# A change to a kernel

A Trainium2 kernel in Tile. Each change is traced through the code before it is run; then its result is given, and at the end why.

## The inputs

From the reference program:

~~~python
D_MODEL = 2048
BATCH = 1
SEQ = 256
DEPTH = 2
GRID_W = 64
CTX_LEN = 256
N_EVEN = (DEPTH + 1) // 2
N_ODD = DEPTH // 2
CONV_W = 3 * D_MODEL // 4
CONV_K = 31
SSM_W = D_MODEL // 4
SSM_P = 16
SSM_G = SSM_W // SSM_P
SSM_N = 64
EVEN_IN = 2 * CONV_W + SSM_W
EVEN_MIX = CONV_W + SSM_W
SGU_W = D_MODEL
SGU_CHUNK = 128
SGU_HEADS = 8
SGU_HD = SGU_W // SGU_HEADS
D_FF = 2 * D_MODEL
RMS_EPS = 1e-6
LN_EPS = 1e-5
kernel_name = 'hybrid_conv_s5_sgu_dit_block'
_first_inputs = setup_inputs
_narrow_inputs = setup_inputs
~~~

The reference program's inputs, by name, type and shape:

~~~text
x: float32 [1, 256, 2048]
c: float32 [1, 2048]
ctx: float32 [1, 256, 2048]
c_ctx: float32 [2048]
ada_w: float32 [2, 2048, 12288]
ada_b: float32 [2, 12288]
norm_g: float32 [2, 2, 2048]
final_g: float32 [2048]
e_w_in: float32 [1, 2048, 3584]
e_conv_w: float32 [1, 31, 1536]
e_conv_b: float32 [1, 1536]
e_ln_g: float32 [1, 1536]
e_ln_b: float32 [1, 1536]
s5_a_re: float32 [1, 2, 32, 64]
s5_a_im: float32 [1, 2, 32, 64]
s5_log_step: float32 [1, 2, 32]
s5_b_re: float32 [1, 2, 32, 64, 16]
s5_b_im: float32 [1, 2, 32, 64, 16]
s5_c_re: float32 [1, 2, 32, 16, 64]
s5_c_im: float32 [1, 2, 32, 16, 64]
s5_d: float32 [1, 512]
s5_glu_w: float32 [1, 512, 512]
s5_glu_b: float32 [1, 512]
e_w_out: float32 [1, 2048, 2048]
o_w_in: float32 [1, 2048, 4096]
o_ln_g: float32 [1, 2048]
o_ln_b: float32 [1, 2048]
o_sgu_w: float32 [1, 8, 128, 128]
o_sgu_b: float32 [1, 8, 128]
o_w_out: float32 [1, 2048, 2048]
f_w_in: float32 [2, 2048, 8192]
f_conv_w: float32 [2, 3, 3, 8192]
f_conv_b: float32 [2, 8192]
f_w_out: float32 [2, 4096, 2048]
~~~

## The kernel

This version passes the check below. Parts that the changes do not touch are left out, as marked.

~~~python
from contextlib import ExitStack
import numpy as np
import concourse.bass as bass
import concourse.tile as tile
from concourse import mybir
F32 = mybir.dt.float32
F32R = mybir.dt.float32r
I32 = mybir.dt.int32
AF = mybir.ActivationFunctionType
OP = mybir.AluOpType
PSUM = bass.MemoryType.PSUM
D = 2048
KT = D // 128
CW = 1536
CT = CW // 128
MAGIC = 12582912.0
AHEAD = 250
RAW = 4
EARLY = 4
RAWS = 2
NT = 2
AH0 = (0, 100, 50)
CH = ((0, 4), (4, 4), (8, 4), (12, 4))
ORDER = (6, 4, 5)
RC = {0: 3.0, 6: 2.5, 4: 2.5, 5: 2.5}
RS = {4: 2.0, 5: 2.0, 7: 0.4, 8: 2.2}
LD = 160
NB = LD // 2
PE1 = 3
PE2 = 1000000000
PE3 = 4
PE0 = 4
PE4 = 1000000000
ADA_G = 0
PE5 = 2
AHEAD2 = 200
HOLD = 5
HP1 = 30
HP2 = 100
HP3 = 100
HP4 = 1000
PF = 0.62
PO = 0.0
ADA_E = {6: 2.0, 4: 1.2, 5: 1.2}
ADA_C = 0.6
ADA_EO = 1.6
ADA_F0 = [((0.3, 0.48), (0.0, 0.44)), (0.0, 1.0)]
ADA_B = (0, 4, 0)
ADA_O1 = (0.0, 0.8)
ADA_O2 = (0.0, 0.7)
ADA_F1 = [((0.0, 0.54), (0.0, 0.5)), (0.0, 0.0)]
TWO_PI = 6.283185307179586
class Builder:
    def __init__(self, tc, A, out, ctx):
        self.tc, self.nc, self.A, self.out, self.ctx = tc, tc.nc, A, out, ctx
        e = ctx.enter_context
        self.cp = e(tc.tile_pool(name="cp", bufs=1))
        self.wp = e(tc.tile_pool(name="wp", bufs=1))
        self.xp = e(tc.tile_pool(name="xp", bufs=1))
        self.sp = e(tc.tile_pool(name="sp", bufs=2))
        self.dp = e(tc.tile_pool(name="dp", bufs=2, space=bass.MemoryType.DRAM))
        self.pp = e(tc.tile_pool(name="pp", bufs=1, space=PSUM))
        self.bg = []
        self.credit = 0.0
        self.pq = []
        self.cv = []
        self.ccredit = 0.0
        self.split_n = 0
        self.pool_every = 4
        self.ahead = AHEAD
    def const(self, name, shape, src=None, dtype=F32, eng=None):
        t = self.cp.tile(shape, dtype, name=name)
        if src is not None:
            (eng or self.nc.scalar).dma_start(t, src)
        return t
    def small(self, name, shape, dtype=F32, bufs=2):
        return self.sp.tile(shape, dtype, name=name, tag=name, bufs=bufs)
    def tmp(self, name, shape, dtype=F32):
        return self.tmpp.tile(shape, dtype, name=name, tag=name)
    def mm_bank(self):
        return self.pp.tile([128, 512], F32, name="mm", tag="mm", bufs=4)
    def tp_bank(self):
        return self.pp.tile([128, 512], F32, name="tp", tag="tp", bufs=2)
    def ms_bank(self):
        return self.pp.tile([128, 512], F32, name="ms", tag="ms", bufs=1)
    def ad_bank(self):
        return self.pp.tile([128, 512], F32, name="ad", tag="ad", bufs=1)
    def later(self, fns, cost):
        self.bg += [(cost, f) for f in fns]
    def pump(self, budget):
        self.credit = min(self.credit, 0.0) + budget
        while self.bg and self.credit > 0:
            c, f = self.bg.pop(0)
            self.credit -= c
            f()
    def cpump(self, budget):
        self.ccredit = min(self.ccredit, 0.0) + budget
        while self.cv and self.ccredit > 0:
            c, f = self.cv.pop(0)
            self.ccredit -= c
            f()
    def drain(self):
        while self.bg:
            self.bg.pop(0)[1]()
        self.credit = 0.0
    def split(self, hi, lo, raw):
        nc = self.nc
        nc.scalar.activation(hi, raw, AF.Copy)
        self.split_n += 1
        eng = nc.gpsimd if self.split_n % self.pool_every == 0 else nc.vector
        eng.tensor_sub(lo, raw, hi.bitcast(F32))
    def mm3(self, ps, xh, xl, wh, wl, first, last):
        nc = self.nc
        nc.tensor.matmul(ps, xh, wh, start=first, stop=False)
        nc.tensor.matmul(ps, xh, wl, start=False, stop=False)
        nc.tensor.matmul(ps, xl, wh, start=False, stop=last)
    def groups(self, wap, gs, toks, qs, ada=(0.0, 0.0), rate=None, crate=0.0, width=2, order=None, hold=0,
               hfs=(0, 1)):
        nc = self.nc
        ps = {g: [self.mm_bank() for _ in range(width)] for g in gs}
        steps = len(qs) * len(gs) * len(hfs)
        c0, c1 = 1024 * hfs[0], 1024 * hfs[-1] + 1024
        done = 0
        if order is None:
            order = [(qi, g) for qi in range(len(qs)) for g in gs]
        for qi, g in order:
            q, k0 = qs[qi]
            tq = toks[q] if isinstance(toks, dict) else toks
            if True:
                raw = self.wp.tile([128, 2048], F32, name="raw", tag="raw", bufs=RAW)
                with self.tc.high_priority(self.ahead):
                    nc.sync.dma_start(raw[:, c0:c1], wap[g, q, :, c0:c1])
                for hf in hfs:
                    hi = self.wp.tile([128, 2, 512], F32R, name="hi", tag="hi", bufs=3)
                    lo = self.wp.tile([128, 2, 512], F32R, name="lo", tag="lo", bufs=3)
                    with self.tc.high_priority(self.ahead):
                        self.split(hi.rearrange("p a n -> p (a n)"), lo.rearrange("p a n -> p (a n)"),
                                   raw[:, hf * 1024:(hf + 1) * 1024])
                    for i, (xh, xl, tsl) in enumerate(tq):
                        for a in range(2):
                            kt = k0 + hf * 2 + a
                            self.mm3(ps[g][i], xh[:, kt, tsl], xl[:, kt, tsl], hi[:, a], lo[:, a],
                                     qi == 0 and hf == hfs[0] and a == 0,
                                     qi == len(qs) - 1 and hf == hfs[-1] and a == 1)
                    done += 1
                    if self.pq:
                        self.pq.pop(0)()
                    self.pump(rate if rate is not None else
                              sum(c for c, _ in self.bg) / (steps - done + 1))
                    self.cpump(crate)
                    for k in range(2):
                        if done <= steps - hold:
                            self.ada_pump(0.5 * ada[k], k)
        return ps
    def ada_setup(self, pe, dve):
        self.ada_q = [[i for lv in pe for i in self.ada_items(*lv)], [i for lv in dve for i in self.ada_items_v(*lv)]]
        self.ada_v = dve
        self.ada_credit = [0.0, 0.0]
        self.ada_T = {}
        self.ada_row = {}
    def ada_items(self, l, v):
        nc = self.nc
        st = {}
        def slab(kt):
            def f():
                if kt == 0:
                    st["ps"] = self.ad_bank()
                raw = self.wp.tile([128, 2048], F32, name="raw", tag="raw", bufs=RAW)
                nc.sync.dma_start(raw, self.A["ada_w"][l, v, kt])
                for j in range(4):
                    nc.tensor.matmul(st["ps"][32 * j:32 * j + 32, :], self.cst[:, kt],
                                     raw[:, 512 * j:512 * j + 512], start=kt == 0, stop=kt == KT - 1,
                                     tile_position=(0, 32 * j))
            return f
        def fin():
            acc = self.small("wk", [128, 512], bufs=4)
            nc.sync.dma_start(acc, self.A["ada_b"][l, v])
            nc.vector.tensor_add(acc, st["ps"], acc)
            if v in (2, 5):
                self.gate_out(l, v, acc)
                return
            tp = self.tp_bank()
            for b in range(4):
                nc.tensor.transpose(tp[:, 128 * b:128 * b + 128], acc[:, 128 * b:128 * b + 128], self.ident)
            t = self.cp.tile([128, 2, 16], F32, name=f"adaT{l}{v}")
            src = tp.rearrange("p (b j s r) -> p s j b r", b=4, j=4, s=2, r=16)[:, :, :, :, 0]
            for s in range(2):
                nc.vector.tensor_copy(t[:, s].rearrange("p (j b) -> p j b", j=4), src[:, s])
            self.ada_T[l, v] = t
        return [(1.0, slab(k)) for k in range(KT)] + [(0.0, fin)]
    def ada_items_v(self, l, v):
        nc = self.nc
        st = {}
        def open_():
            acc = st["acc"] = self.yp.tile([128, D], F32, name="adacc", tag="adacc", bufs=1)
            nc.gpsimd.memset(acc, 0.0)
            nc.sync.dma_start(acc[0:1], self.A["ada_r"][l, v])
        def slab(i):
            kt, c = i // 2, slice(1024 * (i % 2), 1024 * (i % 2) + 1024)
            def f():
                if i == 0:
                    open_()
                raw = self.yp.tile([128, 1024], F32, name="rawa", tag="rawa", bufs=2)
                nc.sync.dma_start(raw, self.A["ada_w"][l, v, kt, :, c])
                a = st["acc"][:, c]
                nc.vector.scalar_tensor_tensor(a, raw, self.cst[:, kt, 0:1], a, op0=OP.mult, op1=OP.add)
            return f
        def fin():
            acc = st["acc"]
            ps = self.ms_bank()
            for j in range(4):
                nc.tensor.matmul(ps[32 * j:32 * j + 32, :], self.ones[:, :32], acc[:, 512 * j:512 * j + 512],
                                 start=True, stop=True, tile_position=(0, 32 * j))
            x = self.small("wk", [128, 512], bufs=4)
            nc.scalar.activation(x, ps, AF.Copy)
            if v in (2, 5):
                self.gate_out(l, v, x)
                return
            tp = self.tp_bank()
            for b in range(4):
                nc.tensor.transpose(tp[:, 128 * b:128 * b + 128], x[:, 128 * b:128 * b + 128], self.ident)
            t = self.cp.tile([128, 1, 16], F32, name=f"adaT{l}{v}")
            nc.vector.tensor_copy(t[:, 0].rearrange("p (j b) -> p j b", j=4),
                                  tp.rearrange("p (b j r) -> p j b r", b=4, j=4)[:, :, :, 0])
            self.ada_T[l, v] = t
        return [(0.5, slab(k)) for k in range(2 * KT)] + [(0.5, lambda: None), (0.0, fin)]
    def ada_pump(self, n, k=0):
        q = self.ada_q[k]
        self.ada_credit[k] = min(self.ada_credit[k] + n, max(n, 4.0))
        while q and self.ada_credit[k] >= q[0][0]:
            c, f = q[0]
            q.pop(0)
            f()
            self.ada_credit[k] -= c
    def ada_until(self, table, key):
        q = self.ada_q[key in self.ada_v]
        while key not in table:
            q.pop(0)[1]()
    def gate_out(self, l, v, x):
        d = self.ada_row[l, v] = self.dp.tile([4, 512], F32, name="rowd", tag="rowd")
        self.nc.sync.dma_start(d, x[0:128:32])
    def gate_row(self, l, v):
        self.ada_until(self.ada_row, (l, v))
        row = self.hp.tile([128, D], F32, name="grow", tag="grow")
        for j in range(4):
            self.nc.sync.dma_start(row[:, 512 * j:512 * j + 512],
                                   self.ada_row[l, v][j:j + 1].to_broadcast([128, 512]))
        return row
    def mod_vecs(self, l, which, s=0):
        self.ada_until(self.ada_T, (l, 3 * which))
        self.ada_until(self.ada_T, (l, 3 * which + 1))
        sh, sc = self.ada_T[l, 3 * which], self.ada_T[l, 3 * which + 1]
        gs = self.small("gs", [128, 16])
        self.nc.vector.scalar_tensor_tensor(gs, sc[:, s], 1.0, self.ng[:, l, which], op0=OP.add, op1=OP.mult)
        return gs, sh[:, s]
    def rsqrt(self, v, w, tag, pool=None):
        nc = self.nc
        pool = pool or self.sp
        def tl(n, dtype=F32):
            return pool.tile([128, w], dtype, name=tag + n, tag=tag + n)
# ... lines 261 to 273 left out
    def ssq_rms(self, ssq, n, tag):
        V = self.nc.vector
# ... lines 276 to 296 left out
    def square_sum(self, src, acc):
        j = self.small("junk", [128, 512], mybir.dt.bfloat16, bufs=1)
        self.nc.scalar.activation(j, src, AF.Square, accum_out=acc)
    def norm_mod(self, h, ssq, l, which, xh, xl):
        nc = self.nc
        gs, sh = self.mod_vecs(l, which)
        with self.tc.high_priority(HP2):
            r = self.ssq_rms(ssq, D, "rn")
        for kc in range(4):
            k = slice(4 * kc, 4 * kc + 4)
            with self.tc.high_priority(HP3 if kc < 1 else HP4):
                self.norm_chunk(4 * kc, 4, [h[:, 0], h[:, 1]], r, gs[:, k], sh[:, k], xh[:, k], xl[:, k])
    def norm_chunk(self, k0, nk, rows, r, gs, sh, xh, xl):
        nc = self.nc
        xr = []
        for t in range(2):
            x = self.small("wk", [128, 512], bufs=4)[:, :128 * nk]
            src = rows[t][:, 128 * k0:128 * (k0 + nk)]
            if t:
                nc.scalar.activation(x, src, AF.Copy, scale=r[:, t:t + 1])
            else:
                nc.vector.tensor_scalar(x, src, r[:, t:t + 1], None, op0=OP.mult)
            xr.append(x)
        for b2 in range(nk // 2):
            tp = self.transposed(xr, 2 * b2)
            for a in range(2):
                kt = b2 * 2 + a
                self.mod_split(xh[:, kt], xl[:, kt], tp[:, a * 256:a * 256 + 256], gs, sh, kt)
    def transposed(self, z, b):
        tp = self.tp_bank()
        for a in range(2):
            for t in range(2):
                c0 = (b + a) * 128
                self.nc.tensor.transpose(tp[:, a * 256 + t * 128:a * 256 + t * 128 + 128], z[t][:, c0:c0 + 128],
                                         self.ident)
        return tp
    def mod_split(self, xh, xl, src, gs, sh, kt):
        nc = self.nc
        nc.scalar.activation(xh, src, AF.Identity, scale=gs[:, kt:kt + 1], bias=sh[:, kt:kt + 1])
        m = self.small("modr", [128, 256])
        if kt % 2:
            nc.scalar.activation(m, src, AF.Identity, scale=gs[:, kt:kt + 1], bias=sh[:, kt:kt + 1])
        else:
            nc.vector.tensor_scalar(m, src, gs[:, kt:kt + 1], sh[:, kt:kt + 1], op0=OP.mult, op1=OP.add)
        nc.vector.tensor_sub(xl, m, xh.bitcast(F32))
    def residual(self, h, ps, g, row, ssq, fg=None):
        nc = self.nc
        c = slice(512 * g, 512 * g + 512)
        for t in range(2):
            m = self.small("wk", [128, 512], bufs=4)
            nc.vector.tensor_mul(m, ps[t], row[:, c])
            nc.vector.tensor_add(h[:, t, c], h[:, t, c], m)
            if ssq is not None:
                self.square_sum(h[:, t, c], ssq[:, t, g:g + 1])
            if fg is not None:
                nc.vector.tensor_mul(h[:, t, c], h[:, t, c], fg[g])
    def out_proj(self, wap, h, row, ah, al, qs, ssq, ada, rate=None, lag=False, fg=None):
        toks = [(ah, al, slice(0, 128)), (ah, al, slice(128, 256))]
        n = len(qs)
        plan = [([0, 1], [(q, g) for g in (0, 1) for q in range(n - 1)] + [(n - 1, 0), (n - 1, 1)])] if lag else \
            [([g], None) for g in (0, 1)]
        for gs, order in plan + [([2], None), ([3], None)]:
            ps = self.groups(wap, gs, toks, qs, ada, rate, order=order, hold=HOLD if gs == [3] else 0)
            for g in gs:
                with self.tc.high_priority(HP1):
                    self.residual(h, ps[g], g, row, ssq, fg)
    def xpair(self):
        return (self.xp.tile([128, KT, 256], F32R, name="xh", tag="xh"),
                self.xp.tile([128, KT, 256], F32R, name="xl", tag="xl"))
    def setup(self):
        nc, A = self.nc, self.A
        self.cT = self.const("cT", [128, 2, 16], A["cT"], eng=nc.sync)
        self.ident = self.const("ident", [128, 128], A["ident"])
        self.ng = self.const("ng", [128, 2, 2, 16], A["norm_g"])
        self.ones = self.cp.tile([128, 128], F32, name="ones")
        nc.gpsimd.memset(self.ones, 1.0)
        sil = self.small("sil", [128, 2, 16], bufs=1)
        nc.scalar.activation(sil, self.cT, AF.Silu)
        self.cst = self.cp.tile([128, 16, 32], F32, name="cst")
        for s in range(2):
            nc.vector.tensor_copy(self.cst[:, :, 16 * s:16 * s + 16],
                                  sil[:, s, :, None].to_broadcast([128, 16, 16]))
        self.ada_setup([(0, 2), (0, 3), (0, 4), (0, 5)], [(1, 1), (1, 0), (1, 2), (1, 4), (1, 3), (1, 5)])
    def row_rms(self, rows, tag):
        ssq = self.small(tag, [128, 2, 4], bufs=1)
        for t in range(2):
            for g in range(4):
                self.square_sum(rows[t][:, 512 * g:512 * g + 512], ssq[:, t, g:g + 1])
        return self.ssq_rms(ssq, D, tag + "r")
    def ada0_items(self, k0, nk):
        nc = self.nc
        st = {}
        n, no = 128 * nk, 8 // nk
        def slab(s):
            def f():
                if s == 0:
                    st["ps"] = self.ad_bank()
                if s % 3:
                    raw = self.wp.tile([128, 2048], F32, name="raw", tag="raw", bufs=RAW)
                else:
                    raw = self.startp.tile([128, 2048], F32, name="raws", tag="raws", bufs=RAWS)
                nc.sync.dma_start(raw, self.A[f"ada0_w{nk}"][k0 // nk, s])
                for o in range(no):
                    for w in range(2):
                        j = 2 * w + o % 2
                        c = (w * no + o) * n
                        nc.tensor.matmul(st["ps"][32 * j:32 * j + 32, :n], self.cst[:, no * s + o],
                                         raw[:, c:c + n], start=s == 0 and o < 2,
                                         stop=s == 16 // no - 1 and o >= no - 2, tile_position=(0, 32 * j))
            return f
        def fin():
            kc, h = k0 // 4, k0 % 4
            acc = self.small("wk", [128, 512], bufs=4)
            nc.scalar.dma_start(acc[:, :n], self.A["ada0_b"][kc, :, 128 * h:128 * h + n])
            nc.vector.tensor_add(acc[:, :n], st["ps"][:, :n], acc[:, :n])
            tp = self.tp_bank()
            for b in range(nk):
                nc.tensor.transpose(tp[:, 128 * b:128 * b + 128], acc[:, 128 * b:128 * b + 128], self.ident)
            if h == 0:
                self.ada0 = (self.cp.tile([128, 2, 2, 4], F32, name=f"ada0T{kc}"),
                             self.cp.tile([128, 2, 4], F32, name=f"ada0g{kc}"))
            t, g = (x[..., h:h + nk] for x in self.ada0)
            src = tp[:, :n].rearrange("p (b w o s r) -> p o w s b r", b=nk, w=2, o=2, s=2, r=16)[:, :, :, :, :, 0]
            for w in range(2):
                nc.vector.tensor_copy(t[:, w], src[:, 0, w])
                nc.vector.tensor_add(t[:, w], t[:, w], src[:, 1, w])
            for s in range(2):
                nc.vector.scalar_tensor_tensor(g[:, s], t[:, 0, s], 1.0, self.ng[:, 0, 0, k0:k0 + nk],
                                               op0=OP.add, op1=OP.mult)
            self.mod0 = [(self.ada0[1][:, s], self.ada0[0][:, 1, s]) for s in range(2)]
        return [slab(k) for k in range(16 // no)] + [fin]
    def exp(self, x, out, tag):
        nc, v = self.nc, self.nc.vector
        w = x.shape[1]
        a = self.tmp(tag + "a", [128, w])
        k = self.tmp(tag + "k", [128, w])
        r = self.tmp(tag + "r", [128, w])
        p = self.tmp(tag + "p", [128, w])
        s = self.tmp(tag + "s", [128, w], I32)
        v.tensor_scalar(a, x, -87.0, 88.0, op0=OP.max, op1=OP.min)
        v.tensor_scalar(k, a, 1.4426950408889634, MAGIC, op0=OP.mult, op1=OP.add)
        v.tensor_scalar(k, k, MAGIC, None, op0=OP.subtract)
        v.scalar_tensor_tensor(r, k, -0.693359375, a, op0=OP.mult, op1=OP.add)
        v.scalar_tensor_tensor(r, k, 2.12194440e-4, r, op0=OP.mult, op1=OP.add)
        co = [1.0 / 5040, 1.0 / 720, 1.0 / 120, 1.0 / 24, 1.0 / 6, 0.5, 1.0]
        v.tensor_scalar(p, r, co[0], None, op0=OP.mult)
        for c in co[1:]:
            v.scalar_tensor_tensor(p, p, c, r, op0=OP.add, op1=OP.mult)
        v.tensor_scalar(s, k, 127.0, 8388608.0, op0=OP.add, op1=OP.mult)
        v.scalar_tensor_tensor(out, p, 1.0, s.bitcast(F32), op0=OP.add, op1=OP.mult)
    def s5_discretize(self):
        nc, A = self.nc, self.A
        v = nc.vector
        par = self.tmp("s5par", [128, 3, 32])
# ... lines 451 to 453 left out
        q = self.cp.tile([128, 8, 32], F32, name="s5q")
        abr, abi, fr, fi, m4, u = (q[:, i] for i in range(6))
        self.s5 = dict(abr=abr, abi=abi, fr=fr, fi=fi, m4=m4, u=u)
        are, aim, ls = par[:, 0], par[:, 1], par[:, 2]
# ... lines 458 to 505 left out
    def s5_powers(self):
        v = self.nc.vector
        pw = self.s5pw = self.cp.tile([128, 2, 8, 32], F32, name="s5pw")
# ... lines 509 to 522 left out
    def s5_set(self, p):
        c = self.s5c_
        return dict(bc=c.tile([128, 2, 2, 2, 4, 16], F32, name="bc_in", tag="bc_in"),
                    R=p.tile([128, 2, 2, 4, 5, 16], F32, name="RC", tag="RC"),
                    B=p.tile([128, 2, 2, 4, 4, 16], F32, name="BC", tag="BC"),
                    t=[c.tile([128, 4, 5, 16], F32, name=f"ct{i}", tag=f"ct{i}") for i in range(2)])
    def s5_compact(self, T, p):
        nc, A, G = self.nc, self.A, self.nc.gpsimd
        st = {}
        def load():
            st.update(self.s5_set(p))
            nc.gpsimd.dma_start(st["bc"], A["s5_bc"][T])
            for s in range(2):
                G.tensor_copy(st["B"][:, :, s, :, 0], st["bc"][:, 0, :, s])
            self.s5T[T] = (st["R"], st["B"])
        def cmul(key, d, part):
            def f():
                e0, n, k0, j = (0, 3, 1, 0) if key == "B" else (3, 5, 0, 1)
                us = slice(16 * d + 4 * T, 16 * d + 4 * T + 4)
                a = [self.s5pw[:, s, e0:e0 + n, us].rearrange("p e q -> p q e")[:, :, :, None]
                     .to_broadcast([128, 4, n, 16]) for s in range(2)]
                i = [st["bc"][:, j, d, s][:, :, None, :].to_broadcast([128, 4, n, 16]) for s in range(2)]
                o = st[key][:, d, part, :, k0:k0 + n]
                t1, t2 = (t[:, :, :n] for t in st["t"])
                G.tensor_mul(t1, i[part], a[0])
                G.tensor_mul(t2, i[1 - part], a[1])
                (G.tensor_add if part else G.tensor_sub)(o, t1, t2)
            return f
        return [load] + [cmul(k, d, s) for d in range(2) for k in "BR" for s in range(2)]
    def s5_input(self, u):
        for tt in range(4):
            self.nc.vector.transpose(out=self.X[:, :, 32 * tt:32 * tt + 32],
                                     in_=u[tt].rearrange("p (b n) -> p b n", n=32))
    def s5_static(self, sp):
        z = {}
        for d in range(2):
            z["R", d] = sp.tile([128, 2, 4, 5, 32], F32, name=f"R{d}")
            z["K", d] = sp.tile([128, 4, 4, 32], F32, name=f"K{d}")
        z["BA"] = sp.tile([128, 2, 4, 4, 32], F32, name="BA")
        for t in z.values():
            self.nc.gpsimd.memset(t, 0.0)
        self.s5z = z
    def s5_tables(self, T, d, t, k):
        nc, V = self.nc, self.nc.vector
        us = slice(d * 16 + 4 * T, d * 16 + 4 * T + 4)
        cs = self.csp.tile([128, 2, 4, 128], F32, name="cs", tag="cs", bufs=NT)
# ... lines 569 to 577 left out
    def s5_group(self, T, d, sp):
        nc, A = self.nc, self.A
        V, G = nc.vector, nc.gpsimd
# ... lines 581 to 583 left out
        R, K, BA = self.s5z["R", d], self.s5z["K", d], self.s5z["BA"]
        e0 = 3 if d == 0 else 0
        def tl(name, shape, dtype=F32):
            return sp.tile(shape, dtype, name=name, tag=name)
        fs = []
        def tables():
            st["cs"] = self.s5cs.pop((T, d), None)
            if st["cs"] is None:
                st["cs"] = self.s5_tables(T, d, tl("ta", [128, 4, 128]), tl("tb", [128, 4, 128]))
        def expand():
            while self.pq:
                self.pq.pop(0)()
            RC, BC = self.s5T[T]
# ... lines 597 to 606 left out
        def gt():
            st["G"] = tl("G", [128, 2, 4, 128])
            for s in range(2):
                tp = self.ms_bank()
                for q in range(4):
                    nc.tensor.transpose(tp[:, 128 * q:128 * q + 128],
                                        BA[:, s, q].rearrange("p i c -> p (i c)"), self.ident)
                nc.scalar.activation(st["G"][:, s].rearrange("p q n -> p (q n)"), tp, AF.Copy)
        fs.append((0.0, gt))
        def kf():
            ps = self.ms_bank()
            pv = ps.rearrange("p (q i c) -> p q i c", q=4, i=4)
            for q in range(4):
# ... lines 620 to 637 left out
        def smm():
            st["S"] = []
            for s in range(2):
                tp = self.tp_bank()
                for q in range(4):
                    nc.tensor.matmul(tp[:, 128 * q:128 * q + 128], st["G"][:, s, q], self.X[:, 4 * T + q],
                                     start=True, stop=True)
                st["S"].append(tp)
        fs.append((0.0, smm))
        def order(ap):
            a = ap.rearrange("p q (z c) -> p q z c", z=2)
            return a if d == 0 else a[:, :, :, ::-1]
        def rot():
            c, s_ = st["cs"][:, 0], st["cs"][:, 1]
            Sr, Si = (order(x.rearrange("p (q c) -> p q c", q=4)) for x in st["S"])
            v4 = lambda x: x.rearrange("p q (z c) -> p q z c", z=2)
            ta, tb = (tl(n, [128, 4, 128]) for n in ("ta", "tb"))
            w = st["w"] = tl("w", [128, 2, 4, 128])
            V.tensor_mul(v4(ta), Si, v4(s_))
            V.tensor_mul(v4(w[:, 0]), Sr, v4(c))
            V.tensor_mul(v4(tb), Sr, v4(s_))
            V.tensor_mul(v4(w[:, 1]), Si, v4(c))
            V.tensor_add(w[:, 0], w[:, 0], ta)
            V.tensor_sub(w[:, 1], w[:, 1], tb)
        fs.append((3.6, rot))
        def scan(s):
            def f():
                for q in range(4):
                    o = st["w"][:, s, q]
                    a = s5["m4"][:, d * 16 + 4 * T + q:d * 16 + 4 * T + q + 1].to_broadcast([128, 128])
                    V.tensor_tensor_scan(o, a, o, 0.0, op0=OP.mult, op1=OP.add)
            return f
        fs += [(0.8, scan(s)) for s in range(2)]
        def unrot():
            H = st["H"] = tl("H", [128, 2, 4, 64])
# ... lines 673 to 685 left out
        def ymm():
            ps = self.ms_bank()
            w = 1 if d == 0 else 0
            for q in range(4):
# ... lines 690 to 703 left out
    def s5_gelu(self, T):
        nc = self.nc
        def f():
            if T == 0:
                self.yT = self.s5c_.tile([128, 2, 2, 4, 5, 16], F32, name="RC", tag="RC")
                self.yT = self.yT.rearrange("p a b c d e -> p (a b c d e)")[:, :1024].rearrange("p (T n) -> p T n", T=4)
            t = self.small("modr", [128, 256])
            nc.vector.transpose(out=t.rearrange("p (h q c) -> p q h c", h=2, c=32),
                                in_=self.yall[:, 4 * T:4 * T + 4].rearrange("p q (h n) -> p q h n", h=2))
            tp = self.tp_bank()
            for h in range(2):
                nc.tensor.transpose(tp[:, 128 * h:128 * h + 128], t[:, 128 * h:128 * h + 128], self.ident)
            nc.scalar.activation(self.yT[:, T].rearrange("p (h n i) -> p h n i", h=2, i=4),
                                 tp[:, :256].rearrange("p (h i n) -> p h n i", h=2, i=4), AF.Gelu_apprx_tanh)
        return f
    def s5_output(self, mh, ml):
        nc = self.nc
        y = self.yT
        gw = self.wp.tile([128, 2048], F32, name="raw", tag="raw", bufs=RAW).rearrange("p (k n) -> p k n", k=4)
        nc.sync.dma_start(gw, self.A["glu_w"])
        for m in range(4):
            ps = (self.ms_bank, self.tp_bank)[m % 2]()
            for k in range(4):
                nc.tensor.matmul(ps[:, :256], gw[:, k, 128 * m:128 * m + 128], y[:, k], start=k == 0, stop=k == 3)
# ... lines 728 to 732 left out
    def conv_setup(self, p):
        nc, A = self.nc, self.A
        self.cvF = p.tile([128, 8, NB], F32, name="cvF")
        nc.scalar.dma_start(self.cvF, A["cv_f"])
        self.cvG = p.tile([NB, 2, 128], F32, name="cvG")
        nc.scalar.dma_start(self.cvG, A["cv_g"])
        self.cvT = p.tile([32, 3 * NB + 128], F32, name="cvT")
        nc.scalar.dma_start(self.cvT, A["cv_t"])
        self.z2 = p.tile([128, 2, CW], F32, name="z2")
        self.bst = p.tile([128, 2, 3, 6], F32, name="bst")
        self.cvp = p
    def conv31(self, m, z):
        nc = self.nc
        V = nc.vector
        st = {}
        c = slice(256 * m, 256 * m + 256)
        def taps():
            t = st["t"] = self.cvp.tile([32, 256], F32, name="cvt", tag="cvt")
            nc.scalar.dma_start(t, self.A["e_conv_w"][:, c])
            w = st["w"] = self.cvp.tile([NB, 3, 256], F32, name="cvw", tag="cvw", bufs=2)
            for k in (0, 1):
                n = 2 - k
                ps = self.tp_bank()
                for i in range(n):
                    nc.tensor.matmul(ps[:NB, 256 * i:256 * i + 256], self.cvT[:, NB * (2 * k + i):NB * (2 * k + i + 1)],
                                     t, start=True, stop=True)
                nc.scalar.activation(w[:, 2 * k:2 * k + n].rearrange("p a n -> p (a n)"), ps[:NB, :256 * n], AF.Copy)
        def fwd(b):
            def f():
                ps = st["f", b] = self.tp_bank()
                for part in range(2):
                    for t in range(2):
                        nc.tensor.matmul(ps[:NB, 256 * part:256 * part + 256], self.cvF[:, 4 * b + 2 * part + t],
                                         z[:, t], start=t == 0, stop=t == 1)
            return f
        def prod(b):
            def f():
                ps = st["f", b][:NB].rearrange("p (s n) -> p s n", s=2)
                p, q = (self.small("wk", [128, 512], bufs=4)[:NB].rearrange("p (s n) -> p s n", s=2) for _ in range(2))
                V.tensor_mul(p, ps, st["w"][:, 0, None].to_broadcast([NB, 2, 256]))
                V.tensor_mul(q, ps[:, ::-1], st["w"][:, 1:3])
                V.tensor_add(p, p, q)
                st["p", b] = p
            return f
        def inv():
            ps = self.ms_bank()
            for b in range(2):
                o = ps[:, 256 * b:256 * b + 256]
                for part in range(2):
                    nc.tensor.matmul(o, self.cvG[:, part], st["p", b][:, part], start=part == 0, stop=False)
                nc.tensor.matmul(o, self.cvT[:, 3 * NB:], st["t"], start=False, stop=True)
            nc.scalar.activation(self.z2[:, :, c], ps.rearrange("p (b n) -> p b n", b=2), AF.Copy)
            if m % 2:
                for t in range(2):
                    V.bn_stats(self.bst[:, t, m // 2], self.z2[:, t, 256 * m - 256:256 * m + 256])
        return [(0.0, taps), (0.0, fwd(0)), (0.0, fwd(1)), (2.2, prod(0)), (2.2, prod(1)), (0.8, inv)]
    def even(self):
        nc, A, tc = self.nc, self.A, self.tc
        right = lambda name: tc.tile_pool(name=name, bufs=1, side="right")
        self.setup()
        W, WO = A["e_w_in"], A["e_w_out"]
# ... lines 794 to 799 left out
        self.X = x_pool.__enter__().tile([128, 16, 128], F32, name="X")
# ... lines 801 to 805 left out
        rows2 = lambda: [cxp.tile([128, D], F32, name=f"row{t}", tag=f"row{t}") for t in range(2)]
# ... lines 807 to 809 left out
        acc = {g: [ap.tile([128, 512], F32, name=f"acc{g}{i}") for i in range(2)] for g in range(EARLY)}
        startp = right("startp")
        rp = self.startp = self.tmpp = startp.__enter__()
        for t in range(2):
            nc.sync.dma_start(lat[t], A["xp"][t])
        self.s5_discretize()
        for f in self.s5_compact(0, self.s5c_) + self.s5_compact(1, s5d_):
# ... lines 817 to 822 left out
        def mod_x(k0, nk):
            k = slice(k0, k0 + nk)
            m = slice(k0 % 4, k0 % 4 + nk)
            self.norm_chunk(k0, nk, lat, rl, *(x[:, m] for x in self.mod0[0]), self.xh[:, k], self.xl[:, k])
            if k0 % 4 == 0:
                mod.append(self.mod0[1])
        def mod_c(kc):
            c = [ccp_.tile([128, 4, 256], F32R, name="cc" + n, tag="cc" + n, bufs=2) for n in "hl"]
            self.norm_chunk(4 * kc, 4, ctx, rc, *mod[kc], *c)
            return [(*c, h) for h in halves]
        self.pool_every = 10 ** 9
        mod_x(*CH[0])
        tt = [rp.tile([128, 4, 128], F32, name=n) for n in ("ta", "tb")]
# ... lines 836 to 841 left out
        def gate(m, pg):
            while self.cv:
                self.cpump(1.0)
            z = self.cvp.tile([128, 2, 256], F32, name="zg", tag="zg")
            for t in range(2):
                s = self.small("modr", [128, 256])
                nc.scalar.activation(s, pg[t][:, :256], AF.Sigmoid)
                nc.vector.tensor_mul(z[:, t], s, pg[t][:, 256:])
            self.cv += self.conv31(m, z)
        for ci, (k0, nk) in enumerate(CH):
            last = ci == len(CH) - 1
            self.ahead = AH0[min(ci, 2)]
            items = [] if last else self.ada0_items(*CH[ci + 1])
            share = -(-len(items) // max(EARLY - 1, 1))
            if ci == len(CH) - 2:
                self.pool_every = PE0
            if last:
                ctx = rows2()
                for t in range(2):
                    nc.sync.dma_start(ctx[t], A["cp"][t])
                startp.__exit__(None, None, None)
                zcp = tc.tile_pool(name="zcp", bufs=1)
                self.conv_setup(zcp.__enter__())
            for g in range(EARLY):
# ... lines 866 to 879 left out
                for _ in range(share):
                    if items:
                        items.pop(0)()
        self.ahead = AHEAD
        accp.__exit__(None, None, None)
        ccp = right("ccp")
# ... lines 886 to 937 left out
        self.hp = self.ctx.enter_context(tc.tile_pool(name="hp", bufs=1))
        h = self.hp.tile([128, 2, D], F32, name="h")
        for t in range(2):
            nc.sync.dma_start(h[:, t], A["x"][t])
        row = self.gate_row(0, 2)
        self.pool_every = PE3
# ... lines 944 to 956 left out
    def ln_items(self):
        nc = self.nc
        V = nc.vector
        st = {}
        def stats():
            mv = st["mv"] = self.small("lnmv", [128, 2, 2], bufs=1)
            for t in range(2):
                V.bn_aggr(mv[:, t], self.bst[:, t].rearrange("p g s -> p (g s)"))
            vv = self.small("ov", [128, 2], bufs=1)
            V.tensor_scalar(vv, mv[:, :, 1], 1e-5, None, op0=OP.add)
            st["r"] = self.rsqrt(vv, 2, "rn")
            st["b"] = self.small("lnb", [128, 1], bufs=1)
            V.scalar_tensor_tensor(st["b"], mv[:, 1, 0:1], -1.0, st["r"][:, 1:2], op0=OP.mult, op1=OP.mult)
        def norm(k):
            def f():
                c = slice(512 * k, 512 * k + 512)
                V.tensor_scalar(self.z2[:, 0, c], self.z2[:, 0, c], st["mv"][:, 0, 0:1], st["r"][:, 0:1],
                                op0=OP.subtract, op1=OP.mult)
                nc.scalar.activation(self.z2[:, 1, c], self.z2[:, 1, c], AF.Identity, scale=st["r"][:, 1:2],
                                     bias=st["b"])
            return f
        def apply(b):
            def f():
                tp = self.transposed([self.z2[:, t] for t in range(2)], 2 * b)
                s = self.small("wk", [128, 512], bufs=4).rearrange("p (a n) -> p a n", a=2)
                for a in range(2):
                    ct = 2 * b + a
                    nc.scalar.activation(s[:, a], tp[:, 256 * a:256 * a + 256], AF.Silu,
                                         scale=self.ecp[:, 0, ct:ct + 1], bias=self.ecp[:, 1, ct:ct + 1])
                hi = self.mh[:, 2 * b:2 * b + 2]
                nc.scalar.activation(hi, s, AF.Copy)
                V.tensor_sub(self.ml[:, 2 * b:2 * b + 2], s, hi.bitcast(F32))
            return f
        return [stats] + [f for k in range(3) for f in (norm(k), apply(2 * k), apply(2 * k + 1))]
    def odd(self, ah, al):
        nc, A = self.nc, self.A
        lat = [(self.xh, self.xl, slice(0, 128)), (self.xh, self.xl, slice(128, 256))]
        q4 = [(q, 4 * q) for q in range(4)]
        W = A["o_w_in"]
        with self.tc.tile_pool(name="op", bufs=1) as op:
            sw = op.tile([128, 8, 128], F32, name="sguw")
            nc.scalar.dma_start(sw, A["sgu_w"])
            sb = op.tile([128, 8], F32, name="sgub")
            nc.scalar.dma_start(sb, A["sgu_b"])
            v = op.tile([128, 2, D], F32, name="v")
            bst = op.tile([128, 2, 4, 6], F32, name="bst")
            both = self.groups(W, [4, 5], lat, q4, (PF * ADA_O1[0], PO * ADA_O1[1]))
            for g in range(4):
                if g > 1:
                    both = self.groups(W, [4 + g], lat, q4, ADA_O1)
                ps = both[4 + g]
                for t in range(2):
                    nc.scalar.activation(v[:, t, 512 * g:512 * g + 512], ps[t], AF.Gelu_apprx_tanh)
                    nc.vector.bn_stats(bst[:, t, g], v[:, t, 512 * g:512 * g + 512])
            mv = op.tile([128, 2, 2], F32, name="mv")
            for t in range(2):
                nc.vector.bn_aggr(mv[:, t], bst[:, t].rearrange("p g s -> p (g s)"))
            vv = self.small("ov", [128, 2], bufs=1)
            nc.vector.tensor_scalar(vv, mv[:, :, 1], 1e-5, None, op0=OP.add)
            r = self.rsqrt(vv, 2, "rn")
            rows = {}
            def norm(t, g):
                def f():
                    c = slice(512 * g, 512 * g + 512)
                    x = v[:, t, c]
                    if t == 0:
                        rows[g] = op.tile([128, 2, 512], F32, name="lnrow", tag="lnrow", bufs=1)
                        nc.sync.dma_start(rows[g], bass.AP(tensor=A["o_ln"].tensor,
                                                           offset=A["o_ln"].offset + 512 * g,
                                                           ap=[[0, 128], [D, 2], [1, 512]]))
                    nc.vector.tensor_scalar(x, x, mv[:, t, 0:1], r[:, t:t + 1], op0=OP.subtract, op1=OP.mult)
                    nc.vector.tensor_mul(x, x, rows[g][:, 0])
                    nc.vector.tensor_add(x, x, rows[g][:, 1])
                return f
            for g in range(4):
                for t in range(2):
                    self.bg.append((1.6, norm(t, g)))
            for g in range(4):
                ps = self.groups(W, [g], lat, q4, ADA_O1)[g]
                us = []
                for t in range(2):
                    s = self.ad_bank() if t else self.ms_bank()
                    for hh in range(2):
                        hd = 2 * g + hh
                        nc.tensor.matmul(s[:, 256 * hh:256 * hh + 256], sw[:, hd],
                                         v[:, t, 256 * hd:256 * hd + 256], start=True, stop=True)
                    u = self.small("wk", [128, 512], bufs=4)
                    nc.scalar.activation(u, ps[t], AF.Gelu_apprx_tanh)
                    for hh in range(2):
                        c = slice(256 * hh, 256 * hh + 256)
                        hd = 2 * g + hh
                        nc.vector.scalar_tensor_tensor(u[:, c], s[:, c], sb[:, hd:hd + 1], u[:, c],
                                                       op0=OP.add, op1=OP.mult)
                    us.append(u)
                def tr(g=g, us=us):
                    for b in range(2):
                        tp = self.tp_bank()
                        for a in range(2):
                            for t in range(2):
                                c0 = (2 * b + a) * 128
                                nc.tensor.transpose(tp[:, a * 256 + t * 128:a * 256 + t * 128 + 128],
                                                    us[t][:, c0:c0 + 128], self.ident)
                        kt = 4 * g + 2 * b
                        o = ah[:, kt:kt + 2].rearrange("p a n -> p (a n)")
                        nc.scalar.activation(o, tp, AF.Copy)
                        nc.vector.tensor_sub(al[:, kt:kt + 2].rearrange("p a n -> p (a n)"), tp, o.bitcast(F32))
                self.bg.append((1.2, tr))
            self.drain()
    def conv9(self, z, ct, dst):
        nc = self.nc
        st = {}
        fs = []
        c0 = (ct % 4) * 128
        def tr():
            tp = self.tp_bank()
            st["tp"] = tp
            for a in range(2):
                for t in range(2):
                    nc.tensor.transpose(tp[:, a * 256 + t * 128:a * 256 + t * 128 + 128],
                                        z[t][:, c0 + 128 * a:c0 + 128 * a + 128], self.ident)
            for a in range(2):
                nc.scalar.activation(dst[:, a], tp[:, 256 * a:256 * a + 256], AF.Identity,
                                     scale=self.fcw[:, ct + a, 4:5], bias=self.fcb[:, ct + a:ct + a + 1])
        fs.append(tr)
        def tap(dy, dx):
            def f():
                y0, y1 = max(0, -dy), 4 - max(0, dy)
                x0, x1 = max(0, -dx), 64 - max(0, dx)
                for a in range(2):
                    s = st["tp"][:, 256 * a:256 * a + 256].rearrange("p (y x) -> p y x", y=4)
                    o = dst[:, a].rearrange("p (y x) -> p y x", y=4)
                    w = self.fcw[:, ct + a, 3 * dy + dx + 4:3 * dy + dx + 5]
                    oo = o[:, y0:y1, x0:x1]
                    nc.vector.scalar_tensor_tensor(oo, s[:, y0 + dy:y1 + dy, x0 + dx:x1 + dx], w, oo,
                                                   op0=OP.mult, op1=OP.add)
            return f
        for dy in (-1, 0, 1):
            for dx in (-1, 0, 1):
                if dy or dx:
                    fs.append(tap(dy, dx))
        return fs
    def ffn(self, l, h, ssq, ada, ada_out):
        nc, A = self.nc, self.A
        lat = [(self.xh, self.xl, slice(0, 128)), (self.xh, self.xl, slice(128, 256))]
        q4 = [(q, 4 * q) for q in range(4)]
        W, WO = A["f_w_in"][l], A["f_w_out"][l]
        with self.tc.tile_pool(name=f"fp{l}", bufs=1) as fp:
            self.fcw = fp.tile([128, 64, 9], F32, name="fcw")
            nc.scalar.dma_start(self.fcw, A["f_conv_w"][l])
            self.fcb = fp.tile([128, 64], F32, name="fcb")
            nc.scalar.dma_start(self.fcb, A["f_conv_b"][l])
            row = fg = None
            both = self.groups(W, [0, 8], lat, q4, (PF * ada[0][0], 0.0))
            def half(g, gi):
                if g not in both:
                    both.update(self.groups(W, [g], lat, q4, ada[gi // 4] if g else (ada[0][0], 0.0)))
                z = []
                for t in range(2):
                    zt = fp.tile([128, 512], F32, name="z", tag="z", bufs=4)
                    nc.scalar.activation(zt, both[g][t], AF.Copy)
                    z.append(zt)
                return z
            for hh in range(2):
                ah = self.yp.tile([128, KT, 256], F32R, name="ah", tag="ah")
                al = self.yp.tile([128, KT, 256], F32R, name="al", tag="al")
                for i in range(4 * hh, 4 * hh + 4):
                    za = half(i, i)
                    ca = []
                    for b in range(2):
                        c = fp.tile([128, 2, 256], F32, name="ca", tag="ca", bufs=3)
# ... lines 1127 to 1129 left out
                    for b in range(2):
                        c = fp.tile([128, 2, 256], F32, name="cg", tag="cg", bufs=2)
                        self.later(self.conv9(zg, 32 + 4 * i + 2 * b, c), 0.6)
                        def fin(c=c, a=ca[b], kt=4 * (i - 4 * hh) + 2 * b, ah=ah, al=al):
                            nc.scalar.activation(c, c, AF.Silu)
                            nc.vector.tensor_mul(a, a, c)
                            nc.scalar.activation(ah[:, kt:kt + 2], a, AF.Copy)
                            nc.vector.tensor_sub(al[:, kt:kt + 2], a, ah[:, kt:kt + 2].bitcast(F32))
                        self.bg.append((1.2, fin))
                if row is None:
                    row = self.gate_row(l, 5)
                if hh == 1 and l == 1:
                    fg = [fp.tile([128, 512], F32, name="z", tag="z", bufs=4) for _ in range(4)]
                    for g in range(4):
                        nc.sync.dma_start(fg[g], bass.AP(tensor=A["final_g"].tensor,
                                                         offset=A["final_g"].offset + 512 * g,
                                                         ap=[[0, 128], [1, 512]]))
                qs = [(4 * hh + q, 4 * q) for q in range(4)]
                self.out_proj_tail(WO, h, row, ah, al, qs, ssq if hh == 1 else None, ada_out, fg)
    def out_proj_tail(self, wap, h, row, ah, al, qs, ssq, ada, fg):
        self.drain()
        self.out_proj(wap, h, row, ah, al, qs, ssq, ada, lag=True, fg=fg)
    def new_ssq(self):
        return self.small("ssq", [128, 2, 4])
    def program(self, stop=99):
        nc, A = self.nc, self.A
# ... lines 1156 to 1159 left out
        self.yp = self.ctx.enter_context(self.tc.tile_pool(name="yp", bufs=1))
        if stop == 2:
            return dict(h=h)
        self.pool_every = PE5
        self.ahead = AHEAD2
        for l in range(2):
            if l == 1:
                self.xh, self.xl = self.xpair()
                self.ada_pump(ADA_B[1])
                self.norm_mod(h, ssq, 1, 0, self.xh, self.xl)
                ah = self.yp.tile([128, KT, 256], F32R, name="ah", tag="ah")
                al = self.yp.tile([128, KT, 256], F32R, name="al", tag="al")
                self.odd(ah, al)
                ssq = self.new_ssq()
                row = self.gate_row(1, 2)
                self.out_proj(A["o_w_out"], h, row, ah, al, q4, ssq, ADA_O2)
                if stop == 4:
                    return dict(h=h)
            self.xh, self.xl = self.xpair()
            self.ada_pump(ADA_B[2 * l])
            self.norm_mod(h, ssq, l, 1, self.xh, self.xl)
            ssq = self.new_ssq()
            self.ffn(l, h, ssq, *(ADA_F0 if l == 0 else ADA_F1))
            if stop == 3 + 2 * l:
                return dict(h=h)
        with self.tc.high_priority(HP2):
            r = self.ssq_rms(ssq, D, "rn")
            for t in range(2):
                for g in (0, 2):
# ... lines 1189 to 1192 left out
                    nc.scalar.activation(x, x, AF.Copy, scale=r[:, t:t + 1])
                    nc.sync.dma_start(self.out[t, :, c], h[:, t, c])
def tile_w(w):
    K, N = w.shape
    return w.reshape(K // 512, 4, 128, N // 512, 512).transpose(3, 0, 2, 1, 4).reshape(N // 512, K // 512, 128, 2048)
def chan(v):
    s = v.shape
    return np.moveaxis(v.reshape(*s[:-1], s[-1] // 128, 128), -1, 0)
def layout(i):
    i = {k: np.asarray(v) for k, v in i.items()}
    A = {}
# ... lines 1204 to 1222 left out
    A["norm_g"] = chan(i["norm_g"])
    A["ada_w"] = i["ada_w"].reshape(2, KT, 128, 6, D).transpose(0, 3, 1, 2, 4)
    A["ada_r"] = i["ada_b"].reshape(2, 6, 1, D)
    b = i["ada_b"].reshape(2, 6, 4, 512)
    A["ada_b"] = np.repeat(b, 32, axis=2)
    for nk in {n for _, n in CH}:
        w = i["ada_w"][0][:, :2 * D].reshape(2 * nk, 8 // nk, 128, 2, 16 // nk, 128 * nk)[:, :, :, ::-1]
        A[f"ada0_w{nk}"] = w.transpose(4, 0, 2, 3, 1, 5).reshape(16 // nk, 2 * nk, 128, 2048)
    b0 = np.zeros((4, 4, 32, 512), np.float32)
# ... lines 1232 to 1239 left out
    def gn(v):
        return v.reshape(2, 16, 2, 64).transpose(2, 3, 0, 1).reshape(128, 32)
    ls = np.broadcast_to(i["s5_log_step"][0][:, :, None], (2, 32, 64))
    A["s5_par"] = np.stack([gn(i["s5_a_re"][0]), gn(i["s5_a_im"][0]), gn(ls)], 1)
    def state(v):
        return v.reshape(2, 4, 4, 2, 64, 16).transpose(1, 3, 4, 0, 2, 5).reshape(4, 128, 2, 4, 16)
# ... lines 1246 to 1248 left out
    A["s5_d"] = np.tile(i["s5_d"][0].reshape(16, 32).T, (4, 1))
# ... lines 1250 to 1263 left out
def kernel(**inputs):
    import concourse.bacc as bacc
    from concourse.bass_utils import run_bass_kernel_spmd
    arrays = layout(inputs)
    nc = bacc.Bacc("TRN2", target_bir_lowering=False, num_devices=1)
    A = {k: nc.dram_tensor(f"in_{k}", v.shape, mybir.dt.from_np(v.dtype), kind="ExternalInput").ap()
         for k, v in arrays.items()}
    out = nc.dram_tensor("out", (2, 128, D), F32, kind="ExternalOutput").ap()
    with tile.TileContext(nc) as tc, ExitStack() as ctx:
        Builder(tc, A, out, ctx).program()
    r = run_bass_kernel_spmd(nc, [{f"in_{k}": v for k, v in arrays.items()}], core_ids=[0])
    return r.results[0]["out"].reshape(1, 256, D)
~~~

## The check

Each version is built for the chip and then run in the instruction-level simulator with its race detector on. The run must end, and the outputs must be finite and agree with the reference within bounds. A version can fail by a data race, a semaphore race, a deadlock, NaN or inf, wrong values, a read of memory that it has not written, or a refusal by the build. The simulator fills memory that was never written with NaN and refuses most reads of bytes that still belong to an earlier tile. Tile gives a tile its slot at its first write; tiles of one tag take their slots in the order in which the code first writes them, while other ready work may be reordered; a deadlock over slots is found when the kernel is built. The race detector takes semaphore waits and drains, with what follows from them, as order. Queue order serves between TensorE's matmuls and transposes, except in the row-tile case below; on another engine it does not order a compute instruction's write after an earlier compute instruction's read, whatever the distance. It also counts as data races, when nothing orders them, two engines on one PSUM bank and 32-partition quadrant, reads included; two matmuls from different row tiles of one tiling mode into one bank and quadrant; and two Pool instructions in which different Q7 cores both read or both write the same 16 partitions, the cores being counted from each operand's start partition. A wait on an engine's compute instruction covers its earlier compute instructions. Most reads of SBUF or PSUM bytes last written under another tensor's name are refused, padding included.

## Change 1, to the kernel above

~~~diff
--- before.py
+++ after.py
@@ -44,11 +44,11 @@
 ADA_E = {6: 2.0, 4: 1.2, 5: 1.2}
 ADA_C = 0.6
 ADA_EO = 1.6
-ADA_F0 = [((0.3, 0.48), (0.0, 0.44)), (0.0, 1.0)]
-ADA_B = (0, 4, 0)
-ADA_O1 = (0.0, 0.8)
-ADA_O2 = (0.0, 0.7)
-ADA_F1 = [((0.0, 0.54), (0.0, 0.5)), (0.0, 0.0)]
+ADA_F0 = [((0.5, 0.1), (0.5, 0.1)), (0.75, 0.15)]
+ADA_B = (0, 0, 0)
+ADA_O1 = (1.1, 0.1)
+ADA_O2 = (1.3, 0.1)
+ADA_F1 = [((0.0, 0.2), (0.0, 0.2)), (0.0, 0.0)]
 TWO_PI = 6.283185307179586
 class Builder:
     def __init__(self, tc, A, out, ctx):
@@ -166,7 +166,8 @@
                 if kt == 0:
                     st["ps"] = self.ad_bank()
                 raw = self.wp.tile([128, 2048], F32, name="raw", tag="raw", bufs=RAW)
-                nc.sync.dma_start(raw, self.A["ada_w"][l, v, kt])
+                with self.tc.high_priority(self.ahead):
+                    nc.sync.dma_start(raw, self.A["ada_w"][l, v, kt])
                 for j in range(4):
                     nc.tensor.matmul(st["ps"][32 * j:32 * j + 32, :], self.cst[:, kt],
                                      raw[:, 512 * j:512 * j + 512], start=kt == 0, stop=kt == KT - 1,
@@ -376,7 +377,7 @@
         for s in range(2):
             nc.vector.tensor_copy(self.cst[:, :, 16 * s:16 * s + 16],
                                   sil[:, s, :, None].to_broadcast([128, 16, 16]))
-        self.ada_setup([(0, 2), (0, 3), (0, 4), (0, 5)], [(1, 1), (1, 0), (1, 2), (1, 4), (1, 3), (1, 5)])
+        self.ada_setup([(0, 2), (0, 3), (0, 4), (0, 5), (1, 1), (1, 0), (1, 2), (1, 4), (1, 3)], [(1, 5)])
     def row_rms(self, rows, tag):
         ssq = self.small(tag, [128, 2, 4], bufs=1)
         for t in range(2):
~~~

### Trace

1. The diff by hunks.
- Constants: `ADA_F0`, `ADA_B`, `ADA_O1`, `ADA_O2`, `ADA_F1`. These are pump rates for queue 0 (items that accumulate in the `ad` bank) and queue 1 (VectorE items, `adacc`/`rawa`).
- `ada_items.slab`: the DMA into `raw` (tag `raw`, 4 slots) now stands under `high_priority(self.ahead)`.
- `setup`: levels (1,1), (1,0), (1,2), (1,4), (1,3) move from queue 1 to queue 0; queue 1 keeps (1,5). This touches tags `ad` (1 slot), `raw`, `wk` (4), `tp` (2), tiles `adaT1v` and `rowd`.

2. Lookups after the move. `ada_until` picks `self.ada_q[key in self.ada_v]`, and `ada_v` is now `[(1, 5)]`, so (1,0) to (1,4) are sought in queue 0, which holds them. `mod_vecs` takes `sc[:, s]` with s=0; the tile is now `[128, 2, 16]` instead of `[128, 1, 16]`, and `fin` writes both s. `A["ada_w"]` has shape (2, 6, 16, 128, 2048) and `ada_b` (2, 6, 128, 512), so l=1 is in bounds. In queue 0 (1,1) precedes (1,0), and `mod_vecs(1, 0)` asks for both. Names and shapes close here. The four wider `adaT` tiles add 64 bytes each per partition, which is small.

3. The priority hunk. Can a raised DMA take a slot out of turn? Tiles of one tag are first written in code order, so `raw` slots still follow code order, as the group loads under the same priority do. No lasting wait arises from it.

4. `rowd` comes from the DRAM pool `dp` with `bufs=2`. Its writes are (0,2), (0,5), (1,2), (1,5). `gate_row(0, 2)` is read in `even`, `gate_row(0, 5)` in the first half of `ffn(0)`, which forces (0,5) before anything of level 1 in queue 0. When (1,2) comes, (0,2) has been read. This holds.

5. `tp` in `ffn`. `conv9.tr` keeps one `tp` tile across its taps in `bg`; a `fin` of an ada item may take the other slot between taps. Only one conv9 is open at a time, and `fin`'s transposes and copies stand complete in one call. It closes.

6. `ad` has one slot. Who else writes it? `ada0_items` in `even`, before; and `odd`: `s = self.ad_bank() if t else self.ms_bank()`. In the old code queue 0 ended with (0,5), forced by `gate_row(0, 5)`, so `ad` was free in `odd`. Now queue 0 still has items in `odd`. The question is whether an item is half done when the `s` of t=1 is written, and whether its remainder can still be issued.

7. Position of queue 0. Rates inside `even` are in omitted lines, so take c0 as the slabs done at the start of `ffn(0)`. `mod_vecs(0, 1)` forces (0,3) and (0,4), hence c0 ≥ 48. First half of `ffn(0)`: 16 steps at 0.5·0.62·0.5 = 0.155 give 2.5; six more groups of 8 steps at 0.25 give 12 (the gate half's call is partly omitted, presumably at the same rate). `gate_row(0, 5)` then forces (0,5): 64 slabs. First `out_proj`: 16 + 8 + 3 pumped steps (`hold` 5 on g=3) at 0.375 give 10.1. Second half: 8 groups, 64 steps at 0.25, give 16; second `out_proj` 10.1. Total about 36 past (0,5): (1,1) and (1,0) done, (1,2) open with about 4 slabs. Call any surplus from a larger c0 B.

8. In `odd`. Groups [4, 5]: 16 steps at 0.5·0.62·1.1 = 0.341 give 5.5. Groups 6 and 7: 16 steps at 0.55 give 8.8. (1,2) ends at 16, and (1,4) opens with about 2.5. Group g=0 adds 8·0.55 = 4.4: (1,4) has about 6 to 7 of 16 slabs when the SGU matmuls of g=0 come. After g=1 it has about 11, after g=2 about 15 to 16, and its `fin` is called in group g=3.

9. The wait. `s` for g=0, t=1 needs the only `ad` slot, held by (1,4)'s `st["ps"]`. That tile is released only after all its accessors: slabs up to 15 and `nc.vector.tensor_add(acc, st["ps"], acc)` in `fin`. These are emitted later but do not read `s`, so the scheduler may reorder them ahead. Does that free it? Slabs need `raw` slots and the group matmuls need `mm` banks. Group g=2 reuses the banks of g=0, freed by `nc.scalar.activation(u, ps[t], AF.Gelu_apprx_tanh)`, which does not need `s`. So those can move forward, and reordering could rescue it unless `fin` itself is blocked.

10. `fin` starts with `acc = self.small("wk", [128, 512], bufs=4)`. Code order of `wk` in this stretch: u(0,0), u(0,1), u(1,0), u(1,1), u(2,0), u(2,1), then `acc` of (1,4). u(0,1) needs `s` in `scalar_tensor_tensor(u[:, c], s[:, c], ...)`; u(0,0) is kept until `tr` of g=0, whose `tp` tiles transpose `us[t]` for both t, so the queue of accesses ends only with `us[1]`. u(1,·) waits on the `s` of g=1, which follows the `s` of g=0 in tag `ad`. All four slots stay held. u(2,0) finds none, and `acc` comes after it. So: `s`(0,1) waits for (1,4)'s `ps`; that waits for `acc`; `acc` waits for a `wk` slot; that waits for `tr` of g=0 and so for `s`(0,1). The cycle closes.

11. Does a different B escape? An item open at g=0 escapes only if its `fin` falls in group g=1, where `acc` is the third `wk` tile; that needs at least about 11.6 slabs at that point. If the next item then opens within the same group (a slab is called once credit reaches 1), it stands at most near 4.4 at g=1; its `fin` cannot come before g=3's u tiles, since groups g=2 and g=3 bring only 8.8. Then u(1,·) and u(2,·) fill `wk` and u(3,0) is stuck in front of `acc`. The same cycle results one group later. Queue 0 still has (1,4) and (1,3), so it does not run dry for plausible B. An item ending exactly at a group's end with nothing opened in the next is excluded, since 4.4 credits arrive per group.

12. Remaining places. `ADA_B[1]` = 0 only drops a pump; queue 1 holds just (1,5), forced by `gate_row(1, 5)` in the second `ffn`. The `ad` slot in `out_proj` has no other user. No data race arises, because Tile keeps the `ad` tiles apart in time; values would be right if the schedule existed.

13. Weighing. The one fault found is the slot cycle `ad` – `wk` in `odd`: an ada accumulation left open across the SGU's use of the single `ad` bank. It does not depend on timing, only on code order, and the build's scheduler would meet it first. The unseen rates in `even` shift the phase but hardly let it out. The forecast is a deadlock found at build.

Verdict before the run: it deadlocks (chance of passing: 5 in 100).

### Result

The version deadlocked.

~~~text
DeadlockException: Deadlock detected!
Tile ad_10402 (needed by I-10403, InstMatmult from kernel.py::1042) is waiting for a slot of tag 'ad' (without tag= or offset=, a tile's tag is its name) of pool 'pp' (bufs=1); all of that tag's slots are held by ad_10087.
Tile tp_10727 (needed by I-10728, InstMatmult from kernel.py::1058) is waiting for a slot of tag 'tp' (without tag= or offset=, a tile's tag is its name) of pool 'pp' (bufs=2); all of that tag's slots are held by tp_10451, tp_10458.
Tile ms_10992 (needed by I-10993, InstMatmult from kernel.py::1042) is waiting for a slot of tag 'ms' (without tag= or offset=, a tile's tag is its name) of pool 'pp' (bufs=1); all of that tag's slots are held by ms_10798.
Tile wk_10771 (needed by I-10772, InstDMACopy from kernel.py::178) is waiting for a slot of tag 'wk' (without tag= or offset=, a tile's tag is its name) of pool 'sp' (bufs=4); all of that tag's slots are held by wk_10398, wk_10405, wk_10597, wk_10604.
Tile raw_11029 (needed by I-11030, InstDMACopy from kernel.py::132) is waiting for a slot of tag 'raw' (without tag= or offset=, a tile's tag is its name) of pool 'wp' (bufs=4); all of that tag's slots are held by raw_10833, raw_10873, raw_10927, raw_10967.
If the tiles on a line above must be live at the same time, raise bufs= for their tag or give some of them another tag.
  line 1273, in kernel: with tile.TileContext(nc) as tc, ExitStack() as ctx:
~~~

## Trying a fix

Steps 9 and 10 found it: `ad_10402` is the SGU's `s`, `ad_10087` the open accumulation, and `wk_10771` its `acc` behind four `u` tiles. The moved levels set it off. A repair must keep `s` off `ad`; `ms` suffices, since each `s` closes before the next.

~~~diff
--- before.py
+++ after.py
@@ -1037,5 +1037,5 @@
                 us = []
                 for t in range(2):
-                    s = self.ad_bank() if t else self.ms_bank()
+                    s = self.ms_bank()
                     for hh in range(2):
                         hd = 2 * g + hh
~~~

Only accumulation items now take `ad`, one after another, so in code order each slot is free when asked for. `s` of t=0 ends with its `scalar_tensor_tensor`, before `s` of t=1 opens; `acc` adds one brief tile to at most four `wk` tiles, two of them freed by `tr` beforehand. No bank is added. Left-out rates in `even` and the slightly wider `adaT` tiles in `cp` are the remaining risk, which looks small. Chance of passing: 88 in 100.

The patched version passed the check.

The run confirms that with `s = self.ms_bank()` the version builds and agrees with the reference in the simulator; the patched version was not run on a chip. The patch cures the fault for the check. The try's "must" is too strong: in code order, closing the open item before each t=1 `s` would break the same cycle, though that was not run. The change stays whole, but t=1's SGU matmuls now wait until t=0's `s` has been read, an overlap given up. The run does not test the priority hunk alone, nor isolate the left-out rates in `even`.

## Why change 1 failed

The rule that decides the case comes from the check's slot rule and the code: the tiles of one tag take slots in code order, and each keeps its slot until its last access. An item that holds the single `ad` slot across pumped steps therefore must be able to close without the next `ad` tile.

Before the change queue 0 ended with (0,5), which `gate_row(0, 5)` forced in `ffn(0)`, so `ad` was free throughout `odd`.

On a chip. The build stops while the instructions are being ordered, so no program exists and nothing reaches a chip.

The trace in hindsight. The forecast of a deadlock was right, and steps 6 and 9 decided it, with the cycle that step 10 closes.

Step 8 is false in "its `fin` is called in group g=3": `wk_10771` comes before `ms_10798`, which is g=2's t=0 bank (`ms_10992` is g=3's), so `fin` fell in group g=2. The step's own figures, 2.5 + 13.2 = 15.7 slabs after g=2, were just short of 16.

Step 10 is false in "u(2,0) finds none, and `acc` comes after it": `acc` is the next `wk` tile after u(1,1). The cycle is the same.

Step 7 rested on an unseen start c0 and a partly omitted gate half. The result settles that an item was open at g=0, though not which one.

To carry over. When work that keeps a single-slot PSUM tile open across pumped steps is moved to a later phase, check every other user of that tag there, and whether any step that the tile still needs, its closing step included, asks for a slot (here `wk`) held by tiles that wait for that user.
